# A change to a kernel

A Trainium2 kernel in raw Bass. Each change is traced through the code before it is run; then its result is given, and at the end why.

## The inputs

From the reference program:

~~~python
D_MODEL = 1024
BATCH = 1
SEQ = 512
DEPTH = 2
N_A_LAYERS = DEPTH // 2
N_B_LAYERS = DEPTH - N_A_LAYERS
EPS = 1e-6
CHUNK = 128
A_WIDTH = 2 * D_MODEL
A_GROUP_WIDTH = 256
A_GROUPS = A_WIDTH // A_GROUP_WIDTH
HEAD_DIM = 128
DILATED_GROUPS = ((128, 1), (512, 4), (2048, 16))
N_GROUPS = len(DILATED_GROUPS)
Q_HEADS_PER_GROUP = D_MODEL // HEAD_DIM
KV_HEADS_PER_GROUP = 2
Q_PER_KV = Q_HEADS_PER_GROUP // KV_HEADS_PER_GROUP
N_Q_HEADS = N_GROUPS * Q_HEADS_PER_GROUP
N_KV_HEADS = N_GROUPS * KV_HEADS_PER_GROUP
B_WIDTH = Q_HEADS_PER_GROUP * HEAD_DIM
BAND = 128
DEPTH_2 = 1
HEAD_DIM_2 = 64
FOX_HEADS = 8
DIFF_HEADS = 4
FOX_WIDTH = FOX_HEADS * HEAD_DIM_2
DIFF_WIDTH = DIFF_HEADS * 2 * HEAD_DIM_2
MIX_WIDTH = FOX_WIDTH + DIFF_WIDTH
IN_WIDTH = 3 * FOX_WIDTH + FOX_HEADS + 3 * DIFF_WIDTH
D_FF = ((8 * D_MODEL // 3 + 255) // 256) * 256
BLOCK_Q = 128
_drawn_inputs = setup_inputs
def setup_inputs(seed=0):
    out = dict(first_inputs(seed))
    for name, value in second_inputs(seed + 1).items():
        if name != "x":
            out[name + "_2"] = value
    return out
def setup_inputs(seed=0):
    import zlib
    import numpy as np
    out = dict(_drawn_inputs(seed))
    spreads = {}
    factors = {'a_ada_b': 8.0,
     'a_norm_g': 4.894,
     'a_sgu_g': 8.0,
     'a_b_spatial': 8.0,
     'kv_ada_b': 8.0,
     'kv_norm_g': 8.0,
     'k_norm_g': 8.0,
     'b_ada_b': 8.0,
     'b_norm_g': 8.0,
     'b_q_norm_g': 8.0,
     'ln1_g_2': 42.424,
     'ln2_g_2': 42.761,
     'b_f_2': 192.487,
     'fox_qk_g_2': 59.235,
     'diff_qk_g_2': 64.0,
     'diff_lam_2': 3.196,
     'diff_norm_g_2': 200.0}
    for name, (base, spread) in spreads.items():
        noise = np.random.default_rng([zlib.crc32(name.encode()), seed]).standard_normal(out[name].shape)
        drawn = base * np.exp(spread * noise) if base else spread * noise
        out[name] = __import__('jax').numpy.asarray(drawn.astype(out[name].dtype))
    for name, factor in factors.items():
        out[name] = (out[name] * factor).astype(out[name].dtype)
    return out
~~~

## The kernel

This version passes the check below. Parts that the changes do not touch are left out, as marked.

~~~python
import math
import numpy as np
import concourse.bass as bass
from concourse import mybir
from concourse.alu_op_type import AluOpType as ALU
F32 = mybir.dt.float32
F32R = mybir.dt.float32r
ACT = mybir.ActivationFunctionType
AX = mybir.AxisListType.X
P = 128
TOK = 512
TB = TOK // P
DM = 1024
KT = DM // P
# ... lines 15 to 32 left out
W_OUTB = W_B + 16
W_Q2 = W_OUTB + 4
W_OUT2 = W_Q2 + 12
# ... lines 36 to 113 left out
def program(nc, d):
# ... lines 115 to 128 left out
    h_hi = at("h_hi", [P, KT, TOK], off_h, F32R)
    h_lo = at("h_lo", [P, KT, TOK], off_h + 16 * KB, F32R)
    w_raw = [at(f"w_raw{s}", [P, 2048], take(8 * KB)) for s in range(2)]
# ... lines 132 to 146 left out
    wv_hi = [at(f"wv_hi{s}", [P, 2048], off_whi[s] - 64, F32R) for s in range(2)]
# ... lines 148 to 168 left out
    half_r = at("half_r", [P, P], take(4 * P), F32R)
# ... lines 170 to 276 left out
    G = [nc.alloc_psum_tensor(f"acc{n}", [P, TOK], F32) for n in range(4)]
# ... lines 278 to 289 left out
    w_loaded = [sem("w_loaded0"), sem("w_loaded1")]
# ... lines 291 to 298 left out
    hi_done, lo_done, lo_half_done = sem("hi_done"), sem("lo_done"), sem("lo_half_done")
    mm_done, acc_freed, v_gelu_done = sem("mm_done"), sem("acc_freed"), sem("v_gelu_done")
# ... lines 301 to 337 left out
    def norm2(t, mi):
        return N_2 + 4 * t + max(0, t - 1) + mi
# ... lines 340 to 345 left out
    V_CHUNKS = (*range(2, 8), *range(W_KV + 1, W_B, 2), *(W_Q2 + 3 * t + 2 for t in range(4)))
    def weights_at(u, par):
        if isinstance(u, int) and 2 * u + par in V_CHUNKS:
            return wv_hi[par], wv_lo[par]
# ... lines 350 to 352 left out
    def block_of(i, n):
        return w_raw[FAST[i][2] % 2][:, TOK * n:TOK * n + TOK]
# ... lines 355 to 374 left out
        before = sum(2 if kind == 2 else 1 for kind, qb in UNITS2[:u])
        return before, before % 2
    block = nc.Block()
    with block:
        @block.sync
        def _(sp):
            weights, ada_weights = d["weights"], d["ada"]
            def load(u, par, used=2048):
                src = weights[bass.ds(2 * u + par, 1), :, 0:used].rearrange("a p n -> p (a n)")
                sp.lower_ap_dma(src)
                ge(sp, lo_done, 2 * u + par - 3)
                sp.dma_start(w_raw[par][:, 0:used], src).then_inc(w_loaded[par], 16)
# ... lines 387 to 471 left out
            for w in range(W_KV + 2, W_KV + 6):
                load(*divmod(w, 2))
# ... lines 474 to 477 left out
            with sp.Fori(W_KV // 2 + 3, W_Q2 // 2) as u:
                for par in range(2):
                    load(u, par)
            with sp.Fori(W_Q2 // 2, W_GU1 // 2 + 3) as u:
                for par in range(2):
                    load(u, par)
            def tail_load(n):
# ... lines 485 to 487 left out
                if kind == "whole":
                    sp.wait_ge(lo_done, before - 1)
                else:
                    sp.wait_ge(part_lo_done, PART_AT[before, B22])
                sp.dma_start(w_raw[n % 2][:, 0:used], src).then_inc(w_loaded[n % 2], 16)
# ... lines 493 to 499 left out
        def _(pool):
# ... lines 501 to 512 left out
            nc.gpsimd.memset(half_r[:, :].bitcast(F32), 0.0).then_inc(half_zeroed, 1)
# ... lines 514 to 517 left out
            for e in range(2):
# ... lines 519 to 521 left out
                nc.gpsimd.memset(half_r[part, part].bitcast(F32), 1.0).then_inc(half_ready, 1)
# ... lines 523 to 543 left out
        def _(act):
            eps_col = eps_tile[:, :]
            def to_hi(u, par, used=2048):
                act.wait_ge(w_loaded[par], 16 * u)
                if not (isinstance(u, int) and 2 * u + par == 2):
                    act.wait_ge(mm_done, 4 * u + 2 * par - 2)
                nc.scalar.activation(weights_at(u, par)[0][:, 0:used], w_raw[par][:, 0:used], ACT.Copy).then_inc(hi_done, 1)
# ... lines 551 to 563 left out
            def h_round(e, shift, dilate, kts=range(KT), h=h_hi):
# ... lines 565 to 569 left out
            def shift_row(i, n):
                act.wait_ge(bias_done, i + 1)
                nc.scalar.activation(sh_row[:, 0:n * P], AD[0:2, 0:n * P], ACT.Copy).then_inc(sh_row_out, 1)
            def x_round(i, m, dilate=False):
                act.wait_ge(gs_done, (1, 3, 4)[i])
                if dilate:
                    nc.scalar.activation(four(h_hi[:, m, :]), dilated(x[:, m, :]), ACT.Identity, scale=gscale[:, m:m + 1]).then_inc(xghi_done, 1)
# ... lines 577 to 591 left out
            for kt in range(KT):
                if kt == KT - 1:
                    to_hi(1, 0)
# ... lines 595 to 599 left out
                nc.scalar.activation(h_hi[:, kt, :], h_full[:, kt, :], ACT.Copy).then_inc(hhi_done, 1)
            def v_chunk(u, par, first=False):
                n = 2 * u + par - W_V
                for hb in range(2):
                    act.wait_ge(mm_done, 4 * u + 2 * par + hb + 1)
# ... lines 605 to 619 left out
            to_hi(1, 1)
# ... lines 621 to 623 left out
            to_hi(2, 0)
            v_chunk(1, 0)
            v_chunk(1, 1)
            for u in range(2, W_UZ // 2):
                for par in range(2):
                    to_hi(*next_chunk(u, par))
# ... lines 630 to 639 left out
            def uz_pair(u):
                j = 2 * u - W_UZ
                for par in range(2):
                    to_hi(*next_chunk(u, par))
                    act.wait_ge(mm_done, 4 * u + 2 * par + 1)
                    ge(act, uz_done, j + par - 1)
                    nc.scalar.activation(gelu_u[par][:, :], G[2 * par][:, :], ACT.Gelu_apprx_tanh).then_inc(gelu_done, 1)
                    act.wait_ge(mm_done, 4 * u + 2 * par + 2)
# ... lines 648 to 650 left out
                    nc.scalar.activation(y_hi[:, j + par, :], mixed[par][:, :], ACT.Copy).then_inc(yhi_done, 1)
# ... lines 652 to 657 left out
            for m in range(KT):
                to_hi(*divmod(W_OUTA + m + 1, 2))
                if m == KT - 1:
                    to_hi(W_KV // 2, 1)
# ... lines 662 to 667 left out
            to_hi(W_KV // 2 + 1, 0)
            act.wait_ge(bias_ready, 1)
            for half in range(2):
                act.wait_ge(acc_freed, 2 * W_KV - 15 + half)
                square(pre[half], sq_hi_k[half], sq[half], w_shift[:, half:half + 1])
                if half == 0:
                    to_hi(W_KV // 2 + 1, 1)
            rstd_start(N_K, NB[:, :], P, True)
            rstd_start(N_K + 1, NB[:, :], P)
            for c in range(1, NKV // 2):
                u = W_KV // 2 + c
                for par in range(2):
                    tiles = (4 * c + 2 * par - 4, 4 * c + 2 * par - 3)
                    if (c, par) != (1, 0):
                        to_hi(*next_chunk(u, par))
                    if par == 0:
                        act.wait_ge(mm_done, 4 * u + 1)
# ... lines 685 to 687 left out
                    if par == 0:
                        act.wait_ge(mm_done, 4 * u + 2)
# ... lines 690 to 693 left out
            def head(n, p, mho, attend, project):
# ... lines 695 to 698 left out
                def z_start():
                    act.wait_ge(mm_done, 2 * w0)
# ... lines 701 to 704 left out
                    nc.scalar.activation(z_b[1 - p][:, :], G[1][:, :], ACT.Copy).then_inc(z_freed, 1)
# ... lines 706 to 711 left out
                                         accum_out=row_stat[:, 0, 1, 4 + c:5 + c]).then_inc(exp_done, 1)
                def joint_exp():
                    act.wait_ge(far_ready, m + 1)
                    nc.scalar.activation(row_part[:, :, :], row_far[:, :, :], ACT.Exp).then_inc(far_exp, 1)
                def turn_copy(m, c):
                    act.wait_ge(turn_done, 4 * m + c + 1)
                    ge(act, pv_done, 4 * m + c - 1)
                    width = P * len(TURNS[c])
                    nc.scalar.activation(p_t[c % 2][:, 0:width], (T0, T1)[c % 2][:, 0:width], ACT.Copy).then_inc(pt_act, 1)
                def squares(mi):
                    act.wait_ge(mm_done, 2 * w0 + mi + 1)
                    act.wait_ge(sum_done, k + mi)
                    square(G[mi % 2], sq_hi_q, sq[0])
                if mho is not None:
                    for c in (2, 3):
                        turn_copy(m - 1, c)
                if attend:
                    z_start()
                    exps(0)
                    exps(1)
                if project:
                    to_hi(u0, 1)
                else:
                    to_hi(*divmod(W_OUTB + 1, 2))
                if attend:
                    exps(2)
                    exps(3)
                if mho is not None:
                    out_round(n, p, mho)
                if project:
                    squares(0)
                    rstd_start(k, NB[:, :], P)
                if attend:
                    joint_exp()
                if project:
                    squares(1)
                    rstd_start(k + 1, NB[:, :], P)
                    to_hi(u0 + 1, 0)
                    squares(2)
                if attend:
                    for c in range(2 if project else 4):
                        turn_copy(m, c)
                if project:
                    rstd_start(k + 2, NB[:, :], P)
            def out_round(n, p, mho):
                act.wait_ge(head_out, n - 1)
                nc.scalar.activation(yb_hi[:, mho + 4 * p, :], yb[:, :], ACT.Copy).then_inc(ybhi_done, 1)
            head(0, 0, None, False, True)
            head(1, 1, None, True, True)
            head(2, 0, 0, True, True)
            with act.Fori(2, QH // 2) as i:
                head(2 * i - 1, 1, i - 2, True, True)
                head(2 * i, 0, i - 1, True, True)
            head(QH - 1, 1, QH // 2 - 2, True, True)
            head(QH, 0, QH // 2 - 1, True, False)
            out_round(QH + 1, 1, QH // 2 - 1)
            for c in range(4):
                if c < 3:
                    to_hi(*divmod(W_OUTB + c + 2, 2))
                else:
                    act.wait_ge(wf_zeroed, 1)
                    act.wait_ge(small_loaded, 64)
                    nc.scalar.activation(wf_two[:, :, 0:8], wf_raw[:, :, :], ACT.Copy).then_inc(wfhi_done, 1)
                for m in (2 * c, 2 * c + 1):
                    if m == KT - 1:
                        u, par = divmod(W_Q2 + 1, 2)
                        act.wait_ge(w_loaded[par], 16 * u)
                        act.wait_ge(mm_done, 4 * u + 2 * par - 2)
                        nc.scalar.activation(weights_at(u, par)[0][:, 0:1024], w_raw[par][:, 0:1024], ACT.Copy).then_inc(gate_hi_half, 1)
                    square_x(2, m, 2 * W_OUTB - 15 + m)
                    if m == KT - 1:
                        nc.scalar.activation(weights_at(u, par)[0][:, 1024:2048], w_raw[par][:, 1024:2048], ACT.Copy).then_inc(hi_done, 1)
                    x_round(1, m)
            rstd_start(N_X2, NB[:, :], DM, True)
            h_round(3, SHIFT_1, False, range(KT))
            act.wait_ge(bias_ready, 2)
            act.wait_ge(acc_freed, 2 * W_Q2 - 15)
            square(pre[2], sq_hi_2, sq[0], w_shift[:, 0:1])
            def head_square(mi, bank):
                k = norm2(0, mi)
# ... lines 792 to 798 stand in the diff
            nc.scalar.activation(gate_exp[:, :], gate_abs[:, :], ACT.Exp, scale=-1.0).then_inc(fgate_act, 1)
            rstd_start(norm2(0, 0), NB[:, :], 64, True)
            head_square(1, G[1])
            act.preload_act_table_set("natural_log")
            act.wait_ge(fgate_act, 2)
            nc.scalar.activation(gate_ln[:, :], gate_exp[:, :], ACT.Ln, bias=ones[0:8, 0:1]).then_inc(fgate_act, 1)
            act.preload_act_table_set("natural_log_exp_and_others")
            def turn2_copy(n):
                act.wait_ge(turn2_done, n + 1)
                width = (UNITS2[n % 12][1] + 1) * P
                nc.scalar.activation(pt_2[n % 3][:, 0:width], T0[:, 0:width], ACT.Copy).then_inc(pt2_done, 1)
            def fox_round(a):
                act.wait_ge(pv2_done, 12 * a + 12)
                nc.scalar.activation(m_hi[:, a, :], AD[:, :], ACT.Copy).then_inc(mhi_done, 1)
            def diff_square(a):
                k = norm_d(a)
                act.wait_ge(pv2_done, 12 * a + 10)
                act.wait_ge(sum_done, k)
                square(T1, sq_hi_2, sq[0])
            def diff_round(a):
                act.wait_ge(rstd_done, norm_d(a) + 1)
                nc.scalar.activation(m_hi[:, 4 + a, :], d_out[:, :], ACT.Copy).then_inc(mhi_done, 1)
            def spread_load():
                act.wait_ge(cum_stored, 16)
                for kind in range(2):
                    rows = cum_dram.rearrange("(a k) t -> k a t", k=2)[kind]
                    act.dma_start(c_rows[kind][:, :, :], rows.partition_broadcast(P)).then_inc(c_row_loaded, 16)
            rstd_start(norm2(0, 1), NB[:, :], 64)
            act.wait_ge(fgate_dve, 10)
            act.dma_start(cum_dram, cum[:, :]).then_inc(cum_stored, 16)
            head_square(2, G[2])
            spread_load()
            to_hi(*divmod(W_Q2 + 3, 2))
            rstd_start(norm2(0, 2), NB[:, :], 64)
            head_square(3, G[3])
            rstd_start(norm2(0, 3), NB[:, :], 64)
            for t in range(1, 5):
                w0 = W_Q2 + 3 * t
                a = t - 1
                project = t < 4
                for u in range(12):
                    n = 12 * a + u
                    if n >= 2:
                        turn2_copy(n - 2)
                    if a >= 1 and u == 0:
                        diff_square(a - 1)
                    if project and u == 8:
                        to_hi(*divmod(w0 + 3, 2))
                    kind, qb = UNITS2[u]
                    width = (qb + 1) * P
                    sets = 2 if kind == 2 else 1
                    act.wait_ge(s2_freed, 16 * a + s_reads(u)[0] + sets)
                    for e in range(sets):
                        ex = nc.scalar.activation(s_2[n % 3][:, e, 0:width], s_2[n % 3][:, e, 0:width], ACT.Exp, scale=-1.0,
                                                  bias=stat2[:, 0, n % 2, e:e + 1], accum_out=stat2[:, 1, n % 2, e:e + 1])
                    ex.then_inc(exp2_done, 1)
                    if a >= 1 and u == (3 if project else 2):
                        fox_round(a - 1)
                    if a >= 1 and u == (3 if project else 7):
                        diff_round(a - 1)
                    if t == 4 and u == 5:
                        to_hi(*divmod(W_OUT2 + 1, 2))
                    if project and u in (1, 3, 5, 7):
                        k = norm2(t, u // 2)
                        act.wait_ge(mm_done, 2 * w0 + u // 2 + 1)
                        act.wait_ge(sum_done, k)
                        square(G[u // 2 % 2], sq_hi_2, sq[0])
                    if project and u == 1:
                        to_hi(*divmod(w0 + 1, 2))
                    if a >= 1 and u == (0 if project else 1):
                        rstd_start(norm_d(a - 1), NB[:, :], P)
                    if project and u in (2, 4, 6, 8):
                        rstd_start(norm2(t, u // 2 - 1), NB[:, :], 64)
                    if project and u == 4:
                        to_hi(*divmod(w0 + 2, 2))
            turn2_copy(46)
            diff_square(3)
            turn2_copy(47)
            rstd_start(norm_d(3), NB[:, :], P)
            fox_round(3)
            diff_round(3)
            for c in range(4):
                if c < 3:
                    to_hi(*divmod(W_OUT2 + c + 2, 2))
                for m in (2 * c, 2 * c + 1):
                    if m == KT - 1:
                        to_hi(W_GU1 // 2, 1)
# ... lines 886 to 888 left out
            for kt in range(KT):
                act.wait_ge(hx_done, 8 * 4 + kt + 1)
                src, shift = hx[kt % 2][:, :], mods[:, SHIFT_2 + kt:SHIFT_2 + kt + 1]
                nc.scalar.activation(h_hi[:, kt, :], src, ACT.Identity, bias=shift).then_inc(hhi_done, 1)
# ... lines 893 to 896 left out
            def tail_hi(w, used=2048):
                n, par = ROW_OF["whole", w], w % 2
                act.wait_ge(w_loaded[par], 16 * (n // 2))
# ... lines 900 to 903 left out
                else:
                    act.wait_ge(mm_done, 2 * w - 2)
                done = 0
                if w in W_DOWN:
                    done = used // 2
                    nc.scalar.activation(w_hi[par][:, 0:done], w_raw[par][:, 0:done], ACT.Copy).then_inc(down_hi_half, 1)
                nc.scalar.activation(w_hi[par][:, done:used], w_raw[par][:, done:used], ACT.Copy).then_inc(hi_done, 1)
            def gu_round(q, f):
                act.wait_ge(gu_done, q + 1)
                nc.scalar.activation(gu_hi[:, f, :], gu[q % 2][:, :], ACT.Copy).then_inc(guhi_done, 1)
            def whole_silu(f):
                w = W_GU1 + f
                act.wait_ge(mm_done, 2 * w + 1)
                ge(act, gu_done, f - 1)
                nc.scalar.activation(silu_g[f % 2][:, :], G[2 * (w % 2)][:, :], ACT.Silu).then_inc(silu_done, 1)
            def form_round(n):
                k, t = FORMS[n]
                act.wait_ge(form_done, (3, 1, 2, 4)[n])
                nc.scalar.activation(quarter(f_hi, k, t), quarter(f_full, k, t), ACT.Copy).then_inc(form_hi_done, 1)
            def part_round(i, j):
                group, f, n = FAST[i]
                if j in PLAIN:
                    act.wait_ge(w_loaded[n % 2], 16 * (n // 2))
                else:
                    act.wait_ge(part_made, 3 * i + {P1: 1, T3: 1, T2: 2, T4: 3}[j])
                if i == FAST_OF[group][0]:
                    act.wait_ge(mm_done, 2 * W_DOWN[group] - (2 if j < 4 else 0))
                else:
                    act.wait_ge(product_done, PRODUCT_AT[i - 1, USED_BY[j]])
                nc.scalar.activation(slot_of(fast_hi, j), part_full(i, j), ACT.Copy).then_inc(part_hi_done, 1)
            def half_1_copy(i):
                act.wait_ge(product_done, PRODUCT_AT[i, 1])
                ge(act, gate_first_done, i - 1)
                nc.scalar.activation(half_1[i % 2][:, :], X_BANK[i % 2][:, 0:256], ACT.Copy).then_inc(half_1_out, 1)
            def half_2_copy(i):
                act.wait_ge(product_done, PRODUCT_AT[i, 6])
                ge(act, up_first_done, i - 1)
                nc.scalar.activation(half_2[i % 2][:, :], X_BANK[i % 2][:, 0:256], ACT.Copy).then_inc(half_2_out, 1)
            def half_5_copy(i):
                act.wait_ge(product_done, PRODUCT_AT[i, 5])
                ge(act, up_second_done, i - 1)
                nc.scalar.activation(half_5[i % 2][:, :], Y_BANK[i % 2][:, 0:256], ACT.Copy).then_inc(half_5_out, 1)
            def half_3_copy(i):
                act.wait_ge(product_done, PRODUCT_AT[i, 7])
                nc.scalar.activation(half_3[i % 2][:, :], X_BANK[i % 2][:, 0:256], ACT.Copy).then_inc(half_3_out, 1)
# ... lines 949 to 1006 left out
        def _(dve):
# ... lines 1008 to 1011 left out
            def to_lo(u, par, used=2048):
                dve.wait_ge(hi_done, 2 * u + par - 1)
                ge(dve, lo_done, 2 * u + par - 2)
                hi, lo = weights_at(u, par)
                nc.vector.tensor_tensor(lo[:, 0:used], w_raw[par][:, 0:used], f32(hi[:, 0:used]), ALU.subtract).then_inc(lo_done, 1)
            def to_lo_half(u, par, half):
                dve.wait_ge(hi_done, 2 * u + par - 1)
                dve.wait_ge(lo_done, 2 * u + par - 2)
                part = slice(1024 * half, 1024 * half + 1024)
                return nc.vector.tensor_tensor(w_lo[par][:, part], w_raw[par][:, part], f32(w_hi[par][:, part]), ALU.subtract)
# ... lines 1022 to 1079 left out
            def h_rest(e, kt, shift, dilate, h=(h_hi, h_lo)):
# ... lines 1081 to 1085 left out
            def h_split(e, shift, dilate, h=(h_hi, h_lo), full=False):
# ... lines 1087 to 1094 left out
            def x_rest(i, m, dilate=False):
                dve.wait_ge(xghi_done, 8 * i + m + 1)
                if dilate:
                    src, hi, lo = dilated(x[:, m, :]), four(f32(h_hi[:, m, :])), four(h_lo[:, m, :])
# ... lines 1099 to 1115 left out
            def rescale(n, acc, mm, dilate=False):
                dve.wait_ge(mm_done, mm)
# ... lines 1118 to 1121 left out
            def update_x(m, acc, gate, mm, n, dilate=False):
                dve.wait_ge(mm_done, mm)
# ... lines 1124 to 1155 left out
            for kt in range(KT):
                dve.wait_ge(hhi_done, kt + 1)
                nc.vector.tensor_tensor(h_lo[:, kt, :], h_full[:, kt, :], f32(h_hi[:, kt, :]), ALU.subtract).then_inc(hlo_done, 1)
# ... lines 1159 to 1219 left out
            for m in range(KT):
                u, par = divmod(W_OUTA + m, 2)
# ... lines 1222 to 1239 left out
            to_lo_half(W_KV // 2 + 1, 0, 1).then_inc(lo_done, 1)
# ... lines 1241 to 1249 left out
            for half in range(2):
                dve.wait_ge(mm_done, 2 * W_KV + 3 + half)
# ... lines 1252 to 1261 left out
            for c in range(1, NKV // 2):
# ... lines 1263 to 1283 left out
                for half in range(2):
                    dve.wait_ge(mm_done, 4 * u + 3 + half)
# ... lines 1286 to 1295 left out
            def head(n, p, mh, mho, attend, project):
# ... lines 1297 to 1429 left out
                else:
                    z_divide(0, 2)
                    to_lo(*divmod(W_OUTB + 1, 2))
# ... lines 1433 to 1448 left out
            for c in range(4):
# ... lines 1450 to 1461 left out
                if c < 3:
                    to_lo(*divmod(w + 2, 2))
            x_rest(1, KT - 2)
            u, par = divmod(W_Q2 + 1, 2)
            hi, lo = weights_at(u, par)
            dve.wait_ge(gate_hi_half, 1)
            ge(dve, lo_done, 2 * u + par - 2)
            nc.vector.tensor_tensor(lo[:, 0:1024], w_raw[par][:, 0:1024], f32(hi[:, 0:1024]), ALU.subtract)
            dve.wait_ge(hi_done, 2 * u + par - 1)
            nc.vector.tensor_tensor(lo[:, 1024:2048], w_raw[par][:, 1024:2048], f32(hi[:, 1024:2048]), ALU.subtract).then_inc(lo_done, 1)
# ... lines 1472 to 1475 left out
            rescale(2, G[0][:, :], 2 * W_Q2 + 1)
# ... lines 1477 to 1487 left out
            dve.wait_ge(acc_freed, 2 * W_Q2 - 15)
            shifted(qk[0][0][:, :], pre[2][:, :], w_shift[:, 0:1], gains[:, 1:2], 3)
            to_lo(*divmod(W_Q2 + 2, 2))
            scale_first(norm2(0, 0), qk[0][0][:, :], qk[0][0][:, :], 1.0)
            newton(norm2(0, 0), 64)
            square_rest(32, sq_hi_2, sq[0], sq_lo_2)
            scale_last(norm2(0, 0), qk[0][0][:, :])
# ... lines 1495 to 1520 left out
            def logits2(n):
                a, u = divmod(n, 12)
# ... lines 1523 to 1546 left out
            def weights2(n):
                a, u = divmod(n, 12)
# ... lines 1549 to 1563 left out
            def head_normed(mi, bank):
                scale_first(norm2(0, mi), qk[0][mi][:, :], bank[:, :], gains[:, 1 + mi:2 + mi]).then_inc(acc_freed, 1)
                newton(norm2(0, mi), 64)
                if mi == 2:
                    rest2(norm2(0, 3))
                scale_last(norm2(0, mi), qk[0][mi][:, :])
            def v2_copy(t, half):
                dve.wait_ge(mm_done, 2 * (W_Q2 + 3 * t) + half + 5)
# ... lines 1572 to 1574 left out
            rest2(norm2(0, 2))
            to_lo(*divmod(W_Q2 + 3, 2))
# ... lines 1577 to 1582 left out
            for t in range(1, 5):
                w0 = W_Q2 + 3 * t
                a = t - 1
                project = t < 4
                for u in range(13):
# ... lines 1588 to 1590 left out
                    if u < 12:
                        logits2(n)
                        if project and u in (4, 6, 8):
                            rest2(norm2(t, u // 2 - 1))
# ... lines 1595 to 1598 left out
                    if project and u == 2:
                        rest2(norm2(t, 0))
# ... lines 1601 to 1605 left out
                    if project and u in (2, 12):
                        to_lo(*divmod(w0 + (1 if u == 2 else 3), 2))
# ... lines 1608 to 1615 left out
                    if project and u in (3, 5, 7, 9):
                        mi = u // 2 - 1
                        kn, tile = norm2(t, mi), qk[t % 2][mi][:, :]
# ... lines 1619 to 1621 left out
                    if project and u == 6:
                        to_lo(*divmod(w0 + 2, 2))
# ... lines 1624 to 1627 left out
            to_lo_half(*divmod(W_OUT2 + 1, 2), 0).then_inc(lo_half_done, 1)
            weights2(47)
            to_lo_half(*divmod(W_OUT2 + 1, 2), 1).then_inc(lo_done, 1)
# ... lines 1631 to 1637 left out
            for c in range(4):
# ... lines 1639 to 1643 left out
                if c < 3:
                    to_lo(*divmod(w + 2, 2))
# ... lines 1646 to 1654 left out
            def gate_up_whole(f):
                w = W_GU1 + f
                dve.wait_ge(silu_done, f + 1)
                dve.wait_ge(mm_done, 2 * w + 2)
# ... lines 1659 to 1662 left out
            def tail_lo(w, used=2048):
                par, done = w % 2, 0
                if w in W_DOWN:
                    done = used // 2
                    dve.wait_ge(down_hi_half, W_DOWN.index(w) + 1)
                    nc.vector.tensor_tensor(w_lo[par][:, 0:done], w_raw[par][:, 0:done], f32(w_hi[par][:, 0:done]), ALU.subtract)\
                        .then_inc(down_lo_half, 1)
                dve.wait_ge(hi_done, w - 1)
                nc.vector.tensor_tensor(w_lo[par][:, done:used], w_raw[par][:, done:used], f32(w_hi[par][:, done:used]), ALU.subtract)\
                    .then_inc(lo_done, 1)
# ... lines 1673 to 1685 left out
            def two_sums(i):
                n = FAST[i][2]
                dve.wait_ge(w_loaded[n % 2], 16 * (n // 2))
                if i > 0:
                    dve.wait_ge(part_lo_done, PART_AT[i - 1, T3])
                pairs = w_raw[n % 2][:, 0:3 * TOK].rearrange("p (b n) -> p b n", b=3)
# ... lines 1692 to 1797 left out
        def _(pe):
# ... lines 1799 to 1807 left out
            def columns(out, par, half, kts, hi, lo_kt, pieces=None):
                n = 256 if kts <= KT else P
                wh = w_hi[par][:, 0:kts * n].rearrange("p (k n) -> p k n", k=kts)
                wl = w_lo[par][:, 0:kts * n].rearrange("p (k n) -> p k n", k=kts)
                for kt in pieces or range(kts):
                    a_hi, a_lo = wh[:, kt, P * half:P * half + P], wl[:, kt, P * half:P * half + P]
                    mm(out, a_hi, hi[:, kt, :], kt == 0, False)
                    mm(out, a_hi, lo_kt(kt), False, False)
                    last = mm(out, a_lo, hi[:, kt, :], False, kt == kts - 1)
                return last
            def h_lo_of(kt):
                return h_lo[:, kt, :]
            def rows(out, par, t, lo, n, pieces=range(KT), h=(h_hi, h_lo), w=(wv_hi, wv_lo)):
# ... lines 1821 to 1824 left out
            def chunk_ready(u, par):
                pe.wait_ge(lo_done, 2 * u + par - 1)
            def h_ready(e, kt):
                pe.wait_ge(hlo_done, 8 * e + kt + 1)
# ... lines 1829 to 1856 left out
            def raw_chunk(i, w, halves, hi, lo_kt, freed, k, norm, sq=sq):
                chunk_ready(*divmod(w, 2))
                for half in range(halves):
                    pe.wait_ge(acc_freed, freed + half)
                for kt in range(KT):
                    pe.wait_ge(xglo_done, 8 * i + kt + 1)
                    for half in range(halves):
                        last = columns(G[half][:, :], w % 2, half, KT, hi, lo_kt, (kt,))
                        if kt == KT - 1:
                            last.then_inc(mm_done, 1)
# ... lines 1867 to 1895 left out
            def v_pair(u, first=False):
                for par in range(2):
                    chunk_ready(u, par)
                    for hb in range(2):
# ... lines 1900 to 1906 left out
                        last.then_inc(mm_done, 1)
            pe.wait_ge(csil_ready, 2)
            for kt in range(KT):
# ... lines 1910 to 1912 left out
                for par in range(2):
                    for t in range(TB):
                        last = mm(FIRST_V[par][t][:, 0:256], h_full[:, kt, P * t:P * t + P], w_first[par][:, kt, :], kt == 0, kt == KT - 1)
                        if kt == KT - 1 and t % 2 == 1:
                            last.then_inc(mm_done, 1)
            def rows_late(out, par, t, n):
                wh = wv_hi[par][:, :].rearrange("p (k n) -> p k n", k=KT)
                wl = wv_lo[par][:, :].rearrange("p (k n) -> p k n", k=KT)
                s = slice(P * t, P * t + P)
                for kt in range(KT):
                    mm(out, h_hi[:, kt, s], wh[:, kt, 0:n], kt == 0, False)
                    mm(out, h_hi[:, kt, s], wl[:, kt, 0:n], False, False)
                for kt in range(KT):
                    h_ready(0, kt)
# ... lines 1927 to 1931 left out
            def uz_pair(u):
                jj = 2 * u - W_UZ
                for par in range(2):
# ... lines 1935 to 1940 left out
                    for half in range(2):
                        columns(G[2 * par + half][:, :], par, half, KT, h_hi, h_lo_of).then_inc(mm_done, 1)
# ... lines 1943 to 1951 left out
            def out_a(u, first=False):
                for par in range(2):
# ... lines 1954 to 1956 left out
                    for piece in (range(KT), range(KT, AT - 2), range(AT - 2, AT)):
                        if first and par == 0:
                            pe.wait_ge(ylo_done, piece[-1] + 1)
                        last = columns(G[2 * par][:, :], par, 0, AT, y_hi, lambda kt: y_lo[:, :, P * kt:P * kt + P], piece)
                    last.then_inc(mm_done, 2)
# ... lines 1962 to 1973 left out
            for c in range(NKV // 2):
                w = W_KV + 2 * c
                if c == 0:
                    raw_chunk(0, w, 2, h_hi, h_lo_of, 2 * w - 19, 1, N_X1, sq_a)
                else:
# ... lines 1979 to 1982 left out
                    for half in range(2):
                        pe.wait_ge(acc_freed, 2 * w + half - 19)
                        split_at = 2 if c == 1 else 4
                        columns(G[half][:, :], 0, half, KT, hk_hi, hk_lo_of, range(split_at))
                        if (c, half) == (1, 0):
                            k_squares(0, 0)
                            columns(G[half][:, :], 0, half, KT, hk_hi, hk_lo_of, range(split_at, 4))
# ... lines 1990 to 1995 left out
                        columns(G[half][:, :], 0, half, KT, hk_hi, hk_lo_of, range(split_at, KT)).then_inc(mm_done, 1)
                if c == 0:
                    chunk_ready(w // 2, 1)
                    for kt in range(KT):
                        h_ready(1, kt)
                        for t in range(TB):
                            last = rows(FIRST_KV[t][:, 0:256], 1, t, 0, 256, (kt,), (hk_hi, hk_lo))
                            if kt == KT - 1 and t % 2 == 1:
                                last.then_inc(mm_done, 1)
# ... lines 2005 to 2010 left out
                for half in range(2):
# ... lines 2012 to 2014 left out
                    last.then_inc(mm_done, 1)
                    if half == 0:
                        k_squares(c, 1)
            def head(n, p, attend, project, prior):
# ... lines 2019 to 2022 left out
                def piece(mi):
# ... lines 2024 to 2038 left out
                    for i, kts in enumerate(parts):
                        if first and mi == 0:
                            for kt in kts:
                                h_ready(2, kt)
                        last = columns(G[mi % 2][:, :], mi // 2, mi % 2, KT, h_hi, h_lo_of, kts)
# ... lines 2044 to 2051 left out
                    last.then_inc(mm_done, 1)
# ... lines 2053 to 2095 left out
                else:
                    early_output(1, (0, 4, 1, 5), 6)
                if not project:
                    early_output(1, (2,), 6)
                if attend:
                    turn(0)
                    turn(1)
                if project:
                    piece(3)
                else:
                    early_output(1, (6,), 6)
                if attend:
                    if prior:
                        pe.wait_ge(head_out, m)
                    values(m, q, 0)
                    values(m, q, 1)
                    turn(2)
                    turn(3)
                if not project:
                    early_output(1, (3,), 7)
                    early_output(0, (3,), 7)
            def values(m, q, c):
                if isinstance(m, int) and (m, c) == (0, 0):
                    pe.wait_ge(v_placed, 16 * 16)
                pe.wait_ge(pt_act, 4 * m + c + 1)
                for n, (tile, lo) in enumerate(TURNS[c]):
                    weights = p_t[c % 2][:, P * n:P * n + P]
                    if c < 2:
                        last = mm(natural(AD[:, :], tile), v_b[:, tile - 1 + lo // P, P * q:P * q + P], weights, (c, n) == (0, 0), False)
                    else:
                        g = lo // P - 1
                        last = mm(AD[:, P * tile:P * tile + P], v_b[:, tile, P * (2 * g + q):P * (2 * g + q + 1)], weights, False, (c, n) == (3, 3))
                last.then_inc(pv_done, 1)
            def yb_lo_of(kt):
                return yb_lo[:, kt, :]
            def early_output(half, kts, heads):
                chunk_ready(*divmod(W_OUTB, 2))
                if half == 0:
                    pe.wait_ge(acc_freed, 2 * W_OUTB - 17)
                else:
                    pe.wait_ge(z_freed, QH)
                pe.wait_ge(yblo_done, heads)
                columns(G[half][:, :], W_OUTB % 2, half, KT, yb_hi, yb_lo_of, kts)
            head(0, 0, False, True, False)
            head(1, 1, True, True, False)
            head(2, 0, True, True, True)
            with pe.Fori(2, QH // 2) as i:
                head(2 * i - 1, 1, True, True, True)
                head(2 * i, 0, True, True, True)
            head(QH - 1, 1, True, True, True)
            head(QH, 0, True, False, True)
            values(QH - 1, 1, 2)
            values(QH - 1, 1, 3)
            def output(w0, hi, lo_kt, lo_made, rest, early, between=None):
                late = tuple(kt for kt in range(KT) if kt not in early)
                for c, kts in ((1, early), *((0, (kt,)) for kt in rest), (1, late), (2, range(KT)), (3, range(KT))):
                    w = w0 + c
                    if between and c == 1 and kts is early:
                        pe.wait_ge(lo_half_done, 1)
                    else:
                        chunk_ready(*divmod(w, 2))
                    if c == 0:
                        pe.wait_ge(lo_made, KT - len(rest) + rest.index(kts[0]) + 1)
                    for half in range(2):
                        if c >= 2:
                            pe.wait_ge(acc_freed, 2 * w + half - 19)
                        if between and c == 1 and kts is early and half == 0:
                            columns(G[2 * (w % 2) + half][:, :], w % 2, half, KT, hi, lo_kt, kts[:2])
                            between()
                            chunk_ready(*divmod(w, 2))
                            last = columns(G[2 * (w % 2) + half][:, :], w % 2, half, KT, hi, lo_kt, kts[2:])
                        else:
                            last = columns(G[2 * (w % 2) + half][:, :], w % 2, half, KT, hi, lo_kt, kts)
                        if kts is not early and KT - 1 in kts:
                            last.then_inc(mm_done, 1)
            pe.wait_ge(s_freed, 4 * QH)
            output(W_OUTB, yb_hi, yb_lo_of, yblo_done, (7,), (0, 4))
            raw_chunk(1, W_Q2, 1, xg_hi, xg_lo_of, 2 * W_Q2 - 17, 2, N_X2)
            def head_squares(k, lhs):
# ... lines 2175 to 2184 stand in the diff
            def scores2(n):
                a, u = divmod(n, 12)
                kind, qb = UNITS2[u]
                if kind == 1 or (kind == 0 and qb < 2):
                    return
                before, first = s_reads(u)
                for e in range(2):
                    if 16 * a + before + e >= 2:
                        pe.wait_ge(s2_freed, 16 * a + before + e - 1)
                    if qb < 2:
                        score2(a, 0, qb, e, 256)
                    else:
                        score = score2(a, kind, qb, e, 0)
                        if kind == 0 or e == 1:
                            score.then_inc(qk2_done, 1)
                if qb < 2:
                    for e in range(2):
                        score = score2(a, 2, qb, e, 0)
                    score.then_inc(qk2_done, 3)
            def turn2(n):
                pe.wait_ge(p2_ready, n + 1)
                ge(pe, pt2_done, n)
                for b in range(UNITS2[n % 12][1] + 1):
                    turned = nc.tensor.transpose(T0[:, P * b:P * b + P], s_2[n % 3][:, 0, P * b:P * b + P], ident)
                turned.then_inc(turn2_done, 1)
            def values2(n):
                a, u = divmod(n, 12)
                kind, qb = UNITS2[u]
                if kind == 0:
                    return
                pe.wait_ge(pt2_done, n + 1)
                if u == 2:
                    ge(pe, mlo_done, 2 * a - 1)
                if u == 0:
                    pe.wait_ge(acc_freed, 2 * (W_Q2 + 3 * a) - 10)
                    if a > 0:
                        pe.wait_ge(diff_freed, a)
                q = slice(P * qb, P * qb + P)
                for b in range(qb + 1):
                    s = slice(P * b, P * b + P)
                    if kind == 2:
                        last = mm(T1[:, q], v_2[a % 2][:, b, P:2 * P], pt_2[n % 3][:, s], b == 0, b == qb)
                    else:
                        for e in range(2):
                            half = slice(64 * e, 64 * e + 64)
                            last = mm(AD[half, q], v_2[a % 2][:, b, half], pt_2[(n - 1 + e) % 3][:, s], b == 0, b == qb)
# ... lines 2231 to 2243 stand in the diff
                for tb in range(2):
                    if (mi, tb) == (5, 0):
                        rows(G[1][:, 0:256], W_Q2 % 2, 2, 0, 256, range(4))
                        head_squares(norm2(0, 3), half_r)
                        last = rows(G[1][:, 0:256], W_Q2 % 2, 2, 0, 256, range(4, KT))
                    else:
                        last = rows(G[mi % 2][:, 256 * tb:256 * tb + 256], W_Q2 % 2, 2 * (mi - 4) + tb, 0, 256)
                    if (mi, tb) == (4, 0):
                        head_squares(norm2(0, 2), half_r)
                last.then_inc(mm_done, 1)
            def early_out2(u, second=False):
                i = u + (u > 1) + (u > 4) - (u > 8)
                if second:
                    i += 1
                elif u in (8, 11):
                    return
                kt, half = (0, 4, 1, 5, 2, 6)[i // 2], i % 2
                if u < 2 and not second:
                    pe.wait_ge(lo_done, W_OUT2 - 1)
                    pe.wait_ge(acc_freed, 2 * W_OUT2 + half - 17)
                pe.wait_ge(mlo_done, {2: 5, 6: 6}.get(kt, 4))
                columns(G[half][:, :], W_OUT2 % 2, half, KT, m_hi, m_lo_of, (kt,))
            for t in range(1, 5):
                w0 = W_Q2 + 3 * t
                a = t - 1
                project = t < 4
                for u in range(12):
                    n = 12 * a + u
                    if u == 0:
                        pe.wait_ge(acc_freed, 2 * w0 - 18)
                        pe.wait_ge(rstd_done, norm2(a, 3) + 1)
                    if 3 < n <= 36 and u % 3 == 0:
                        values2(n - 4)
                    if project or u < 2:
                        scores2(n)
                    if n >= 2:
                        turn2(n - 2)
                    if not project and u in (2, 5, 6, 8, 9):
                        scores2(n + 1)
                    if n >= 3 and not (project and u % 3 == 2):
                        values2(n - 3)
                    if not project and u == 3:
                        scores2(n + 1)
                    if project:
                        mi, w = u // 2, w0 + u // 4
                        par = w % 2
                        if u % 4 == 0:
                            pe.wait_ge(lo_done, w - 1)
                        if u == 10 or (u % 2 == 0 and mi < 5):
                            pe.wait_ge(acc_freed, 2 * w0 + mi - 17)
                        for part in range(2):
                            if mi < 4:
                                kt0 = 4 * (u % 2) + 2 * part
                                last = columns(G[mi % 2][:, :], par, mi % 2, KT, h_hi, h_lo_of, (kt0, kt0 + 1))
                            else:
                                last = rows(G[mi % 2][:, 256 * (u % 2):256 * (u % 2) + 256], par, u - 8, 0, 256, range(4 * part, 4 * part + 4))
                        if u % 2 == 1:
                            last.then_inc(mm_done, 1)
                        if u in (2, 4, 6, 8):
                            head_squares(norm2(t, u // 2 - 1), half_r)
                    if t == 4:
                        early_out2(u)
                    if a >= 1 and u == (0 if project else 1):
                        head_squares(norm_d(a - 1), ones_r)
                    if t == 4 and u in (1, 4):
                        early_out2(u, True)
            turn2(46)
            values2(45)
            turn2(47)
            def last_values():
                head_squares(norm_d(3), ones_r)
                values2(47)
            pe.wait_ge(s2_freed, 64)
            output(W_OUT2, m_hi, m_lo_of, mlo_done, (3, 7), (0, 1, 4, 5), last_values)
            def gu_lo_of(kt):
                return gu_lo[:, kt, :]
            raw_chunk(2, W_GU1, 2, xg_hi, xg_lo_of, 2 * W_GU1 - 19, 3, N_X3)
            chunk_ready(W_GU1 // 2, 1)
            for half in range(2):
                pe.wait_ge(acc_freed, 2 * W_GU1 + half - 17)
            for kt in range(KT):
                h_ready(4, kt)
                for half in range(2):
                    last = columns(G[2 + half][:, :], 1, half, KT, h_hi, h_lo_of, (kt,))
                    if kt == KT - 1:
                        last.then_inc(mm_done, 1)
                if kt == 0:
                    shift_turn(2, 2)
            for f in range(2, FF_GROUPS[0][2]):
                w = W_GU1 + f
                chunk_ready(*divmod(w, 2))
                for half in range(2):
# ... lines 2336 to 2339 left out
                    columns(G[2 * (w % 2) + half][:, :], w % 2, half, KT, h_hi, h_lo_of).then_inc(mm_done, 1)
# ... lines 2341 to 2353 left out
            def fast_1(i):
                ge(pe, silu_second, i - 1)
                product(i, B11, x_bank(i), (h_hi, h_lo), 0, 0, True, True)
            def fast_2(i):
                if i >= 2:
                    pe.wait_ge(gate_first_done, i - 1)
                product(i, B21, Z_BANK[i % 2][:, 0:256], (h_hi, h_lo), 1, 0, True, True)
# ... lines 2361 to 2364 left out
            def fast_4(i):
                pe.wait_ge(half_3_out, i + 1)
                product(i, T4, x_bank(i), (h_hi, h_lo), 1, 1, False, True)
# ... lines 2368 to 2380 left out
            for group, (first, count, whole) in enumerate(FF_GROUPS):
# ... lines 2382 to 2403 left out
                for c in range(4):
                    w = W_DOWN[group] + c
                    if c == 0:
                        pe.wait_ge(gate_first_done, chunks[-1] + 1)
                        pe.wait_ge(gulo_done, done - 1)
                        for piece in (range(count // 2), range(count // 2, count - 1), (count - 1,)):
                            if piece[0] == 0:
                                pe.wait_ge(down_lo_half, group + 1)
                            elif piece[-1] == count - 2:
                                chunk_ready(*divmod(w, 2))
                            else:
                                pe.wait_ge(gulo_done, done)
                            for half in range(2):
                                last = columns(G[half][:, :], 0, half, count, gu_hi, gu_lo_of, piece)
                                if piece[-1] == count - 1:
                                    last.then_inc(mm_done, 1)
                    else:
                        chunk_ready(*divmod(w, 2))
                        for half in range(2):
                            if c > 1:
                                pe.wait_ge(acc_freed, 2 * w + half - 25)
                            columns(G[2 * (w % 2) + half][:, :], w % 2, half, count, gu_hi, gu_lo_of).then_inc(mm_done, 1)
# ... lines 2426 to 2486 left out
    arrays.update(weights=weights, ada=np.stack(ada[FIRST_MODS:]), ada_first=ada_first, vecs=np.concatenate(rows, axis=0).T, tiles=tiles, blocks=blocks,
                  x=src["x"][0].T.reshape(KT, P, TOK).transpose(1, 0, 2),
                  spatial=src["a_w_spatial"][0].transpose(2, 0, 1), forget=w_in_2[:, :, 1536:1544])
# ... lines 2490 to 2500 left out
~~~

## The check

Each version is built for the chip and then run in the instruction-level simulator with its race detector on. The run must end, and the outputs must be finite and agree with the reference within bounds. A version can fail by a data race, a semaphore race, a deadlock, NaN or inf, wrong values, a read of memory that it has not written, or a refusal by the build. The simulator fills memory that was never written with NaN and refuses most reads of bytes that still belong to an earlier tile. The race detector takes semaphore waits and drains, with what follows from them, as order. Queue order serves between TensorE's matmuls and transposes, except in the row-tile case below; on another engine it does not order a compute instruction's write after an earlier compute instruction's read, whatever the distance. It also counts as data races, when nothing orders them, two engines on one PSUM bank and 32-partition quadrant, reads included; two matmuls from different row tiles of one tiling mode into one bank and quadrant; and two Pool instructions in which different Q7 cores both read or both write the same 16 partitions, the cores being counted from each operand's start partition. A wait on an engine's compute instruction covers its earlier compute instructions. Most reads of SBUF or PSUM bytes last written under another tensor's name are refused, padding included.

## Change 1, to the kernel above

~~~diff
--- before.py
+++ after.py
@@ -792,7 +792,9 @@
                 act.wait_ge(mm_done, 2 * W_Q2 + mi + 1)
                 act.wait_ge(sum_done, k)
                 square(bank, sq_hi_2, sq[0])
-            to_hi(*divmod(W_Q2 + 2, 2))
+            u, par = divmod(W_Q2 + 2, 2)
+            act.wait_ge(w_loaded[par], 16 * u)
+            nc.scalar.activation(wv_hi[par][:, :], w_raw[par][:, :], ACT.Copy).then_inc(hi_done, 1)
             act.wait_ge(fgate_dve, 7)
             nc.scalar.activation(gate_abs[:, :], gate_x[:, :], ACT.Abs, bias=gate_bias[:, :]).then_inc(fgate_act, 1)
             act.wait_ge(fgate_act, 1)
@@ -2175,10 +2177,14 @@
                 sum_squares(k, k - N_2 + 31, lhs, sq_hi_2, sq_lo_2)
             pe.wait_ge(half_ready, 2)
             pe.wait_ge(acc_freed, 2 * W_Q2 - 16)
+            pe.wait_ge(lo_done, W_Q2)
             for kt in range(KT):
                 h_ready(3, kt)
-                last = columns(G[1][:, :], W_Q2 % 2, 1, KT, h_hi, h_lo_of, (kt,))
-            last.then_inc(mm_done, 1)
+                for mi in (1, 2):
+                    last = columns(G[mi][:, :], (W_Q2 + mi // 2) % 2, mi % 2, KT, h_hi, h_lo_of, (kt,))
+                    if kt == KT - 1:
+                        last.then_inc(mm_done, 1)
+            head_squares(norm2(0, 0), half_r)
             def score2(a, kind, qb, e, lo):
                 half, width = slice(64 * e, 64 * e + 64), (qb + 1) * P
                 return mm(G[2 + e][:, lo:lo + width], qk[a % 2][kind][half, P * qb:P * qb + P], qk[a % 2][kind + 1][half, 0:width], True, True)
@@ -2231,13 +2237,11 @@
                 last.then_inc(pv2_done, 1 if kind == 2 else 2)
             def m_lo_of(kt):
                 return m_lo[:, kt, :]
-            for mi in (2, 3):
-                pe.wait_ge(lo_done, W_Q2)
-                for kt in range(KT):
-                    last = columns(G[mi][:, :], (W_Q2 + 1) % 2, mi % 2, KT, h_hi, h_lo_of, (kt,))
-                    if kt == mi + 1:
-                        head_squares(norm2(0, mi - 2), half_r)
-                last.then_inc(mm_done, 1)
+            for kt in range(KT):
+                last = columns(G[3][:, :], (W_Q2 + 1) % 2, 1, KT, h_hi, h_lo_of, (kt,))
+                if kt == 5:
+                    head_squares(norm2(0, 1), half_r)
+            last.then_inc(mm_done, 1)
             pe.wait_ge(lo_done, W_Q2 + 1)
             for mi in (4, 5):
                 pe.wait_ge(acc_freed, 2 * W_Q2 + mi - 19)
~~~

### Trace

1. Hunks in diff order.
 - ACT: `to_hi(*divmod(W_Q2 + 2, 2))` becomes a `w_loaded[par]` wait and an ACT.Copy of `w_raw[par]` into `wv_hi[par]`, incrementing `hi_done`.
 - PE, first hunk: a new `pe.wait_ge(lo_done, W_Q2)`. One kt loop now accumulates mi = 1 into `G[1]` (chunk W_Q2) and mi = 2 into `G[2]` (chunk W_Q2+1), each with its own `mm_done`. Then comes `head_squares(norm2(0, 0), half_r)`.
 - PE, second hunk: the mi = 2, 3 loop shrinks to mi = 3 into `G[3]`, with `head_squares(norm2(0, 1))` after kt 5 (formerly mi = 3, kt 4). The old `lo_done` wait has moved up.

2. ACT hunk, destination. Does the copy still go to the same tensor? `V_CHUNKS` holds `W_Q2 + 3 * t + 2`, so t = 0 gives W_Q2+2. `weights_at` with an int u returned `wv_hi[par], wv_lo[par]` before. The destination, the source, the width of 2048 and the `hi_done` increment are therefore the same. F32 in SBUF copied to F32R in SBUF is the form `to_hi` already has. Only one thing is gone.

3. That thing is `act.wait_ge(mm_done, 4 * u + 2 * par - 2)`. With w = 2u+par = W_Q2+2 the value is 2·W_Q2+2.
 - Chunk W_Q2 produces two increments. `raw_chunk(1, W_Q2, 1, ...)` has halves = 1 and brings the count to 2·W_Q2+1, which agrees with `rescale(2, G[0][:, :], 2 * W_Q2 + 1)`.
 - The second comes from mi = 1 and brings it to 2·W_Q2+2.
 - The removed wait thus meant that PE had finished reading chunk W_Q2's weights, both halves.

4. Does `wv_hi[par]` share bytes with those weights? Chunk W_Q2 is not in `V_CHUNKS`, and `columns` reads `w_hi[par]` and `w_lo[par]`. The definition of `w_hi` is left out. The printed line is `wv_hi = [at(f"wv_hi{s}", [P, 2048], off_whi[s] - 64, F32R) ...]`, that is, 8192 bytes starting 64 bytes below the offset named for `w_hi`. With `w_hi[s]` at `off_whi[s]`, 8128 of 8192 bytes are common.
 - Parity: W_Q2+2 and W_Q2 have equal parity, so both use slot `W_Q2 % 2`.
 - The mi = 1 pass, `columns(G[mi][:, :], (W_Q2 + mi // 2) % 2, ...)` with mi // 2 = 0, reads that slot, columns 128..255 of each kt block.

5. Does another wait on ACT imply the mi = 1 pass has finished? The waits ahead of the copy from `h_round(3, ...)` on, one at a time:
 - `w_loaded[par]` ≥ 16u: the load waits `ge(sp, lo_done, 2 * u + par - 3)` = W_Q2−1, which is the lo part of chunk W_Q2. That is the DVE's reading of `w_raw`, and says nothing of PE.
 - `acc_freed` ≥ 2·W_Q2−15: chunks c = 2 and 3 of `output` wait for 2w+half−19, so counts −19 to −16 (relative to 2·W_Q2) belong to the four banks of the last outputs. Count −15 is then the freeing of `G[0]` by the rescale, which needs only `mm_done` = 2·W_Q2+1. The mi = 1 pass comes later.
 - `bias_ready` ≥ 2: its producer is left out. It concerns the shift used by `pre[2]`, and no printed line puts an increment for it after the mi = 1 loop.
 - `square(pre[2], ...)` has an omitted body. Its callers place the `mm_done` waits outside it, as `head_square` does.
 - `h_round(3, ...)` precedes the reads, since PE needs `h_ready(3, kt)`. This is an order in the wrong direction.
 So nothing shown orders the copy after the mi = 1 reads.

6. By hand at the place. PE stands after `raw_chunk` with `mm_done` = 2·W_Q2+1. It waits `lo_done` ≥ W_Q2, then kt 0: three matmuls for mi = 1 from `w_hi[W_Q2 % 2]` and `w_lo`, three for mi = 2; a middle trip kt 4 does the same; kt 7 ends mi = 1 with the increment to 2·W_Q2+2. Meanwhile the DVE rescales `G[0]`, ACT squares `pre[2]`, and the copy overwrites the slot. Interleaving mi = 2 puts three more matmuls behind each mi = 1 step, so the mi = 1 reads stretch over about twice the time. The engines run in parallel unless a semaphore stands between them, as the Trainium skill's page "Trainium Architecture — The Big Picture" says. The ACT write and the PE reads are unordered.

7. The DVE follows with the same hole. `to_lo(*divmod(W_Q2 + 2, 2))` writes `wv_lo[par]` after `hi_done` ≥ W_Q2+1, which formerly carried the PE order transitively. If `wv_lo` lies on `w_lo` in the same way (its definition is left out), that is a second write against PE reads.

8. Could the wait be needless because `lo_done` holds the mi = 1 data back? The new `pe.wait_ge(lo_done, W_Q2)` is the lo of chunk W_Q2+1, made before the rescale. It delays PE if anything, and gives ACT no order.

9. PE banks. `G[2]` is written earlier now. `acc_freed` ≥ 2·W_Q2−16 covers all four output banks by the count in step 5, so `G[2]` is free. ACT and DVE work on `G[1]` after count 2·W_Q2+2 while PE writes `G[2]` and `G[3]`: different banks. mi = 2 raises the count to 2·W_Q2+3, matching `head_square(2, G[2])`, whose wait is 2·W_Q2+3.

10. Deadlock? `lo_done` ≥ W_Q2 comes from the DVE's two-part subtraction after `x_rest(1, KT - 2)`. Its ACT side waits `mm_done` ≥ 2·W_Q2, the last output chunk, already issued by PE. `head_squares(norm2(0, 0))` needs the square of `pre[2]`, issued before the copy. `head_squares(norm2(0, 1))` needs `mm_done` 2·W_Q2+2 and the sum of k = 0, both earlier on PE. No cycle appears.

11. Weighing. The certain loss is the removed `mm_done` wait: an ACT write of `wv_hi[W_Q2 % 2]` over bytes that PE still reads as `w_hi` for mi = 1. Should the write land before a read, the read would meet bytes under another name, or wrong weights; that depends on timing, whereas the missing order is there on every schedule. The residual doubt is the unseen placement of `w_hi` and the unseen body of `square`. The forecast is a data race.

Verdict before the run: it fails with a data race (chance of passing: 7 in 100).

### Result

The version failed with a data race.

~~~text
RaceCondition: Single-core race (core 0)
WRITE(wv_hi0_63) without proper synchronization with prior op READ(w_hi0_59) which is PE instruction #3786, but this WRITE is only synchronized with PE instructions through #3782.
Prior Instruction I-9820 :  PE Matmult out=[dt.float32@acc1_set:[[512, 128], [1, 512]]] in=[dt.float32r@h_lo_51_set:[[4096, 128], [1, 512]], dt.float32r@w_hi0_59_set+128:[[2048, 128], [1, 128]]] start_tensor_calc=False stop_tensor_calc=False tile_size=(128, 128) tile_position=(0, 0) 
Current Instruction I-2044 : ACT Activation wait:S[w_loaded0]>=480 out=[dt.float32r@wv_hi0_63_set:[[2048, 128], [1, 2048]]] in=[dt.float32@w_raw0_52_set:[[2048, 128], [1, 2048]], 0, 1, 0] func=ActivationFunctionType.Copy  update:S[hi_done]++1
~~~

## Trying a fix

Steps 3 to 6 found this fault. `wv_hi0` is the copy's destination and `w_hi0` the mi = 1 weights, kt 0 by offset +128. PE #3786 reads them; the copy's waits reach only #3782. A repair can supply the removed `mm_done` wait before the copy.

~~~diff
--- before.py
+++ after.py
@@ -795,4 +795,5 @@
             u, par = divmod(W_Q2 + 2, 2)
             act.wait_ge(w_loaded[par], 16 * u)
+            act.wait_ge(mm_done, 4 * u + 2 * par - 2)
             nc.scalar.activation(wv_hi[par][:, :], w_raw[par][:, :], ACT.Copy).then_inc(hi_done, 1)
             act.wait_ge(fgate_dve, 7)
~~~

The wait is for 2·W_Q2+2, which the last mi = 1 matmul brings about, so it covers every read of that slot. `hi_done` carries the order on to `to_lo`. PE reaches that increment before `head_squares(norm2(0, 0), half_r)`, and needs nothing from the copy until then, so no cycle arises. The interleaved loop stays. What remains is a second fault in the earlier writing of `G[2]` or the moved sums, whose bodies are left out; that seems unlikely. Chance of passing: 90 in 100.

The patched version passed the check.

The pass confirms that the `mm_done` wait of 2·W_Q2+2 was what the copy lacked and, though the patched version was not run on a chip, that the doubt about `G[2]` and the moved sums brought no second fault in the check. The patch cures the race with the removed wait and no other. It gives up the early copy into `wv_hi`, which again waits for the whole mi = 1 pass. The interleaved loop stays.

## Why change 1 failed

The rule is the check's own: semaphore waits make order, and these two accesses to shared bytes had none. Before the change the `mm_done` wait inside `to_hi` protected them. `w_loaded` could not stand in for it, since it follows from `lo_done`, that is, from DVE's subtraction, and not from PE's weight reads.

A chip would be exposed too: the Trainium skill's page "Trainium Architecture — The Big Picture" says that the engines run in parallel, and that unsynced access to the same memory is a real hazard. Whether the copy would land early in a given run was not tested.

The trace in hindsight. Steps 3 to 5 decided it, and they hold: the dropped wait, the shared bytes and the lack of another order.

Step 10 holds in what it names but leaves out a link. `head_squares(norm2(0, 1), half_r)` also takes `sq_lo_2`, which the DVE makes with `square_rest(32, sq_hi_2, sq[0], sq_lo_2)` after `to_lo(*divmod(W_Q2 + 2, 2))`, and that `to_lo` waits for the copy's `hi_done`. That `square_rest` stands after `newton(norm2(0, 0), 64)`, so it is taken to serve the second sum; the one for `norm2(0, 0)` would then lie in left-out lines before the `to_lo`. With the wait restored there is still no cycle, because PE gives the mi = 1 increment before it comes to either `head_squares`. The pass bears this out.

Steps 4, 5 and 7 rested on left-out lines, among them the placement of `w_hi`, the body of `square`, and the placement of `wv_lo`. The result settles the overlap of `wv_hi` with `w_hi`, and shows that nothing unseen gave the order. Step 7's second write stays unconfirmed as a fault; in the patched version `hi_done` carries the order on to it again.

To carry over. When a helper call is replaced by its copy written out, list every wait in the helper and ask which reader each one waited for, including readers of the same bytes under another tensor name.
